# A change to a kernel

A Trainium2 kernel in raw Bass. Each change is traced through the code before it is run; then its result is given, and at the end why.

## The inputs

From the reference program:

~~~python
D_MODEL = 1024
BATCH = 1
SEQ = 512
DEPTH = 2
GRID_W = 64
CTX_LEN = 256
HEAD_DIM = 128
N_HEADS = D_MODEL // HEAD_DIM
N_KV_HEADS = N_HEADS // 4
Q_GROUP = N_HEADS // N_KV_HEADS
Q_BLOCK = 128
ATTN_SCALE = HEAD_DIM ** -0.5
ROPE_THETA = 10000.0
ROPE_PAIRS = HEAD_DIM // 4
CONV_WIDTH = 31
CONV_CH = D_MODEL
POOL_WINDOWS = (2, 4, 8, 16)
POOL_GROUPS = len(POOL_WINDOWS)
POOL_CH = D_MODEL
POOL_GROUP_CH = POOL_CH // POOL_GROUPS
N_BRANCH = 3
D_FF = 2816
FFN_CONV_WIDTH = 3
N_MOD = 6
ATTN_W = N_HEADS * HEAD_DIM
KV_W = N_KV_HEADS * HEAD_DIM
Q_END = ATTN_W
K_END = Q_END + KV_W
V_END = K_END + KV_W
CONV_END = V_END + 2 * CONV_CH
POOL_END = CONV_END + POOL_CH
D_IN = POOL_END + N_BRANCH * D_MODEL
DEEPNORM_ALPHA = (2 * DEPTH) ** 0.25
DEEPNORM_BETA = (8 * DEPTH) ** -0.25
LN_EPS = 1e-5
RMS_EPS = 1e-6
PLE_DIM = 256
EPS = 1e-6
MLA_HEADS = 4
MLA_Q_RANK = 384
MLA_KV_RANK = 256
MLA_NOPE = 128
MLA_ROPE = 64
MLA_V = 128
MLA_WIDTH = MLA_HEADS * MLA_V
GLA_HEADS = 4
def setup_inputs(seed=0):
    out = dict(first_inputs(seed))
    for name, value in second_inputs(seed + 1).items():
        if name != "x":
            out[name + "_2"] = value
    return out
def setup_inputs(seed=0):
    import zlib
    import numpy as np
    out = dict(_drawn_inputs(seed))
    spreads = {}
    factors = {'ctx': 8.0,
     'c_ctx': 5.424,
     'b_ada': 4.355,
     'b_in': 8.0,
     'q_gain': 8.0,
     'k_gain': 8.0,
     'conv_dw_b': 8.0,
     'conv_ln_g': 8.0,
     'conv_ln_b': 8.0,
     'conv_pw_b': 8.0,
     'pool_scale': 6.181,
     'b_out': 7.228,
     'ffn_dw_b': 8.0,
     'ln_mix_2': 2.744,
     'mla_q_norm_2': 8.0,
     'mla_kv_norm_2': 8.0,
     'gla_b_gate_fwd_2': 3.775,
     'gla_b_gate_bwd_2': 3.639,
     'gla_out_norm_2': 5.497,
     'ple_norm_2': 200.0,
     'final_norm_2': 21.588}
    for name, (base, spread) in spreads.items():
        noise = np.random.default_rng([zlib.crc32(name.encode()), seed]).standard_normal(out[name].shape)
        drawn = base * np.exp(spread * noise) if base else spread * noise
        out[name] = jnp.asarray(drawn.astype(out[name].dtype))
    for name, factor in factors.items():
        out[name] = (out[name] * factor).astype(out[name].dtype)
    return out
~~~

## The kernel

This version passes the check below. Parts that the changes do not touch are left out, as marked.

~~~python
import concourse.bass as bass
from concourse import mybir
from contextlib import ExitStack, contextmanager
P = 128
D = 1024
CH = D // P
SEQ, CTX = 512, 256
TOK = SEQ + CTX
LAYERS = 2
HEADS, KV_HEADS, GROUP = 8, 2, 4
TAPS = 31
PAD = TAPS // 2
# ... lines 13 to 33 left out
HALVED = (0,)
# ... lines 35 to 54 left out
for _l in range(LAYERS):
    if _l == 0:
        STAGES += [((_l, "ada"), 0, (0, 0, 0, 1))]
    STAGES += [((_l, "ada_rest"), 0, (0, 0, 1, 1)), ((_l, "conv"), 4, (8, 8, 0, 0)), ((_l, "gate0"), 2, (4, 4, 0, 0)),
               ((_l, "qkv"), 3, (6, 6, 4, 0)), ((_l, "attn"), 0, (16, 16, 32, 16))]
# ... lines 60 to 77 left out
RING, UNIT0, USE = {}, {}, {}
_n, _u = 0, [0] * SLOTS
for _key, _size, _uses in STAGES:
    RING[_key], UNIT0[_key], USE[_key] = _n // SLOTS, _n, list(_u)
# ... lines 82 to 93 left out
def two_blocks(nc, weights, ada_w, pool_w, vec1_d, vec2_d, gla_w_d, x_d, cond_d, ple_d, ple_proj_d, pos_d, consts_d, rope_d,
# ... lines 95 to 98 left out
    with ctx:
# ... lines 100 to 110 left out
        BG = sb("qk_bias", HEADS + KV_HEADS)
        LNG, LNB = sb("ln_mod_gain", CH * 2), sb("ln_mod_bias", CH * 2)
        IDENT, PERM, ONES = sb("ident", P), sb("perm", P), sb("ones", P)
        ONE_OF_HEAD = sb("ones_in_one_column", HEADS + 32)
        FIRST = ONE_OF_HEAD[:, HEADS:HEADS + 32]
        RC = sb("inv_counts", 4 * 16)
        INVF = sb("inv_freq", 1)
        SMALL = sb("small", 40)
# ... lines 119 to 128 left out
        TMP = sb("tmp", 2 * TOK)
# ... lines 130 to 144 left out
        def ada_slot(s, k=0, n=UNIT):
            a = s * UNIT + k
            return AR[:, K0 + a:K0 + a + n] if s < 3 else TMP[:, k:k + n]
# ... lines 148 to 158 left out
        QR = ARENA_N - HEADS * TOK // P
# ... lines 160 to 179 left out
        ROOT, ROOT_Q, ROOT_KV = VEC1T[:, 0:SEQ], VEC1T[:, SEQ:2 * SEQ], TMP[:, SEQ:2 * SEQ]
        STARTS, ROOT_T = TMP[:, 0:SEQ], LNG[:, 0:4]
# ... lines 182 to 187 left out
        def total(d, p):
            return (SMALL[:, 8:24], GB[:, 0:16])[d][:, 8 * p:8 * p + 8]
        def total_exp(d, p, a, b):
            return (SMALL[:, 24:40], GB[:, 16:32])[d][:, 8 * p + a:8 * p + b]
        def gbank(p, a=0, b=512):
            return PS[:, p * 1024 + 512 + a:p * 1024 + 512 + b]
        def half(n):
            return TMP[:, SEQ + n % 2 * SEQ:2 * SEQ + n % 2 * SEQ]
# ... lines 196 to 230 left out
        per_layer = dict(
            qk_bias=1, h_t=0, h_hi=8, h_lo=8, rope_table=16, norm_sq=10, norm_ms=13, norm_done=12, v_mm=1,
            kq_hi=18, kq_lo=18,
            glu=8, taps=CH * TAPS, conv_out=8, attn_s=48, attn_max=48, attn_p=48, attn_t=48, attn_o=24,
# ... lines 235 to 248 left out
        def on(l, name):
            name = name.replace("attn_ctx_", "attn_")
            if (l // LAYERS, name) not in named:
                named[l // LAYERS, name] = sem(f"block{l // LAYERS}_{name}")
            return named[l // LAYERS, name]
# ... lines 254 to 276 left out
        def unit_done(l, st, i, s):
            return (i + RING[l, st]) * SLOTS + s + 1
# ... lines 279 to 300 left out
        def q_root(l, h, m):
            e, g = m % (row_tokens(l) // P), m // (row_tokens(l) // P)
            k = QR + (e * (width(l) // row_tokens(l)) + g) * HEADS + h
# ... lines 304 to 322 left out
        def _(sp):
            sp.dma_start(COND[:, :], cond_d).then_inc(cond_loaded, 16)
            def ada_load(n, slot):
                sp.dma_start(ada_slot(slot), ada_w[bass.ds(n, 1)].rearrange("o p n -> p (o n)"))\
                  .then_inc(ada_landed[slot], 16)
            def unit_load(r, s):
                sp.wait_ge(units_split, r * SLOTS + s - 1)
                sp.dma_start(RAW[:, (s % 2) * UNIT:(s % 2 + 1) * UNIT],
                             weights[bass.ds(r * SLOTS + s, 1)].rearrange("o p n -> p (o n)")).then_inc(raw_landed[s % 2], 16)
            def unit_loads(r0, r1):
                with sp.Fori(r0, r1) as r:
                    for s in range(SLOTS):
                        unit_load(r, s)
            def ada_early_load(i):
                sp.dma_start(ada_early(i), ada_w[i]).then_inc(ada_landed[i // ADA_SLOTS], 16)
            for i in range(ADA_FIRST // 2):
                ada_early_load(i)
            for dst, src in ((VEC1T, vec1_d), (IDENT, consts_d[0]), (PERM, consts_d[1]), (ONES, consts_d[2])):
                sp.dma_start(dst[:, :], src).then_inc(loaded, 16)
            sp.dma_start(RC[:, :], consts_d[3][:, 0:64]).then_inc(loaded, 16)
            for i in range(ADA_FIRST // 2, ADA_FIRST):
                ada_early_load(i)
            for s in range(2):
                sp.dma_start(RAW[:, s * UNIT:(s + 1) * UNIT], weights[s]).then_inc(raw_landed[s], 16)
            sp.wait_ge(on(0, "cond"), 1)
            for k, landed in enumerate((x_half, cond_loaded)):
                part = slice(k * CH // 2 * TOK, (k + 1) * CH // 2 * TOK)
                sp.dma_start(X[:, part], x_d[:, part]).then_inc(landed, 16)
            unit_load(0, 2)
            sp.dma_start(VEC2T[:, :], vec2_d).then_inc(tables_loaded, 16)
            sp.dma_start(MASK[:, :], masks_d).then_inc(tables_loaded, 16)
            with nc.allow_non_contiguous_dma(reason="one value for each partition"):
                sp.dma_start(INVF[:, :], consts_d[3][:, 64:65]).then_inc(tables_loaded, 16)
            first = 0
            for l, st, rounds, n in ADA_LATER:
                if l and st == "conv":
                    unit_load(RING[0, "qkv"], 3)
                    unit_loads(RING[0, "qkv"] + 1, RING[1, "conv"])
                    for s in range(3):
                        unit_load(RING[1, "conv"], s)
                with sp.Fori(0, rounds) as r:
                    for s in range(SLOTS):
                        unit_load(r + (RING[l, st] + (s + 3) // SLOTS), (s + 3) % SLOTS)
                        for a in range(first + s * n, first + (s + 1) * n):
                            sp.wait_ge(on(0, "ada_used"), r * (SLOTS * n // 2) + (a // 2 + ADA_STEPS - 1))
                            if a % ADA_SLOTS == 3:
                                sp.wait_ge(*at_least(l, "h_lo", CH))
                            elif l and a % ADA_SLOTS == 2:
                                sp.wait_ge(*at_least(l, "h_t", 4))
                            elif l:
                                sp.wait_ge(*at_least(0, "ln2_mean", 2))
                            ada_load(r * (SLOTS * n) + (ADA_FIRST + a), a % ADA_SLOTS)
                first += rounds * SLOTS * n
            unit_load(RING[1, "qkv"], 3)
            sp.wait_ge(on(0, "ada_used"), 6 * ADA_STEPS)
            sp.dma_start(GLA_W[:, :], gla_w_d).then_inc(tables_loaded, 16)
            unit_loads(RING[1, "qkv"] + 1, ROUNDS)
            pieces = ((0, 2), (2, 4), (4, 6), (6, 7), (7, 8))
            for c0, c1 in pieces:
                sp.wait_ge(*at_least(2 * LAYERS, "y", c1))
                sp.dma_start(out[:, c0:c1, :], X[:, :].rearrange("p (c t) -> p c t", c=CH)[:, c0:c1, 0:SEQ]).then_inc(stored, 16)
            sp.wait_ge(stored, 2 * 16 + len(pieces) * 16)
            sp.wait_ge(*at_least(0, "x_saved", 32))
        @block.gpsimd
        def _(pool):
            def low_half(r, s):
                raw, w = RAW[:, (s % 2) * UNIT:(s % 2 + 1) * UNIT], slice(s * UNIT, (s + 1) * UNIT)
                pool.wait_ge(hi_done, r * SLOTS + s + 1)
                pool.sem_inc(paced[1], 1)
                nc.gpsimd.tensor_tensor(WL[:, w], raw, WH[:, w].bitcast(f32), ALU.subtract).then_inc(units_split, 1)
            def low_halves(r0, r1):
                pool.wait_ge(units_split, r0 * SLOTS)
                with loop(pool, r1 - r0) as r:
                    for s in range(SLOTS):
                        low_half(r + r0, s)
            def attention_lows(l):
                for h in range(KV_HEADS):
                    pool.wait_ge(*at_least(l, "kq_hi", h + 1))
                    nc.gpsimd.tensor_tensor(key_half(WL, h), AR[:, K0 + h * TOK:K0 + (h + 1) * TOK], key_half(WH, h).bitcast(f32),
                                            ALU.subtract).then_inc(on(l, "kq_lo"), 1)
                for m in range(2 * HEADS):
# ... lines 404 to 415 stand in the diff
        def _(pe):
            def linear(l, st, rounds, sp_, kt=CH, hi=XH, lo=XL, ready=None, ahead=None, behind=None, within=None, by_chunk=False, tb=0,
                       four=None, order=range(SLOTS)):
                def tile(i, s, a, b):
                    if four == "slots":
                        return ps(s, a, b)
                    if four == "banks":
                        return ps(s % 2, s // 2 * 512 + a, s // 2 * 512 + b)
                    return ps(tb + s % 2, a, b)
                def start(i, s):
                    pe.wait_ge(units_split, unit_done(l, st, i, s))
                    if four == "slots":
                        pe.wait_ge(tile_free[s], taken(l, st, s, i))
                    elif four == "banks":
                        pe.wait_ge(tile_free[s % 2], taken(l, st, s % 2, max(use(i, s) - 1, 0)))
                    else:
                        pe.wait_ge(tile_free[tb + s % 2], taken(l, st, tb + s % 2, use(i, s)))
                def single(i, s):
                    if ahead:
                        ahead(i * SLOTS + s)
                    start(i, s)
                    if by_chunk and i * SLOTS + s == CH - 1:
                        return unit_by_chunk(l, s, tb + s % 2, sp_).then_inc(units_used, 1)
                    unit(s, lambda a, b: tile(i, s, a, b), sp_, kt, hi, lo, within if within and i * SLOTS + s == CH - 1 else None).then_inc(units_used, 1)
                    if behind:
                        behind(i * SLOTS + s)
                def first_pair():
                    start(0, 0)
                    start(0, 1)
                    for k in range(kt):
                        for n, s in ORDER_OF_PAIR[k == kt - 1]:
                            w, act = ((WH, hi), (WL, hi), (WH, lo))[n]
                            if n != 1 and s == 0:
                                pe.wait_ge(*at_least(l, ready[n // 2][0], ready[n // 2][1] + k + 1))
                            for o, a, b in sp_:
                                last = nc.tensor.matmul(ps(tb + s, o, o + b - a), w[:, s * UNIT + k * P:s * UNIT + (k + 1) * P],
                                                        act[:, k * TOK + a:k * TOK + b],
                                                        start=(n == 0 and k == 0), stop=(n == 2 and k == kt - 1))
                            if n == 2 and k == kt - 1:
                                last.then_inc(units_used, 1)
                def first_four():
                    together = kt - (3 if len(sp_) > 1 else 2)
                    def products_of(s, n, k):
                        w, act = ((WH, hi), (WL, hi), (WH, lo))[n]
                        if n != 1 and s == 0:
                            pe.wait_ge(*at_least(l, ready[n // 2][0], ready[n // 2][1] + k + 1))
                        for o, a, b in sp_:
                            last = nc.tensor.matmul(tile(0, s, o, o + b - a), w[:, s * UNIT + k * P:s * UNIT + (k + 1) * P],
                                                    act[:, k * TOK + a:k * TOK + b],
                                                    start=(n == 0 and k == 0), stop=(n == 2 and k == kt - 1))
                        return last
                    for k in range(together):
                        for n in range(3):
                            for s in order if k == 0 else range(SLOTS):
                                if k == 0 and n == 0:
                                    start(0, s)
                                products_of(s, n, k)
                    for s in range(SLOTS):
                        for k in range(together, kt):
                            for n in range(3):
                                last = products_of(s, n, k)
                        last.then_inc(units_used, 1)
                    if ahead:
                        for s in range(SLOTS):
                            ahead(s)
                if ready:
                    if four:
                        first_four()
                    else:
                        first_pair()
                        for s in range(2, SLOTS):
                            single(0, s)
                    if behind or ahead:
                        for i in range(1, rounds):
                            for s in range(SLOTS):
                                single(i, s)
                    else:
                        with loop(pe, rounds - 1) as j:
                            for s in range(SLOTS):
                                single(j + 1, s)
                elif ahead:
# ... lines 497 to 588 left out
            def attention(l, st, n, nk, scores, values):
# ... lines 590 to 592 left out
                def t_tile(it):
                    pe.wait_ge(*at_least(l, st + "_p", it + 1))
                    pe.wait_ge(tile_free[2], taken(l, st, 2, it))
                    for k in range(nk):
                        last = nc.tensor.transpose(ps(2, k * P, (k + 1) * P), TMP[:, it % 2 * TOK + k * P:it % 2 * TOK + (k + 1) * P],
# ... lines 598 to 693 left out
            def head_norm(l, j):
                c, t = j - KV_HEADS, j % 2
                pe.wait_ge(*at_least(l, "norm_sq", j + 1))
                if j <= KV_HEADS:
                    pe.wait_ge(tile_free[2], taken(l, "qkv", 2, j))
                if j < KV_HEADS:
                    last = channel_sum(2, TMP[:, t * TOK:(t + 1) * TOK], BOTH, True, True)
                else:
                    n = row_tokens(l)
                    for g in range(width(l) // n):
                        last = nc.tensor.matmul(PS[32 * g:32 * g + 32, 2048:2048 + n], ONE_OF_HEAD[:, HEADS - c:HEADS - c + 32],
                                                TMP[:, t * TOK + g * n:t * TOK + (g + 1) * n], start=(c == 0), stop=(c == HEADS - 1))
                last.then_inc(on(l, "norm_ms"), 1)
            def query_rows_turned(l):
                pe.wait_ge(tile_free[2], taken(l, "qkv", 2, KV_HEADS + 1))
                n, groups = row_tokens(l), width(l) // row_tokens(l)
                for e in range(n // P):
                    last = nc.tensor.matmul(ps(2, 512 + e * groups * HEADS, 512 + (e + 1) * groups * HEADS)
                                            .rearrange("p (g h) -> p g h", g=groups),
                                            AR[0:32 * groups, RIN + e * P:RIN + (e + 1) * P],
                                            IDENT[0:32 * groups, 0:32 * groups].rearrange("p (g x) -> p g x", g=groups)[:, :, 0:HEADS],
                                            start=True, stop=True)
                last.then_inc(on(l, "norm_ms"), 1)
            def block1(l):
# ... lines 718 to 731 left out
                for j in range(KV_HEADS + HEADS):
                    pe.wait_ge(units_split, unit_done(l, "qkv", j // SLOTS, j % SLOTS))
                    pe.wait_ge(tile_free[j % 2], taken(l, "qkv", j % 2, j // 2))
# ... lines 735 to 741 left out
                pe.wait_ge(units_split, unit_done(l, "qkv", 2, 3))
                for t in range(TOK // P):
                    if t % 4 == 0:
                        pe.wait_ge(tile_free[t // 4], taken(l, "qkv", t // 4, 5))
# ... lines 746 to 752 left out
                    if t == 2:
                        head_norm(l, KV_HEADS + HEADS - 1)
# ... lines 755 to 758 left out
                def heads(st, q0, nq, keys):
                    nk, k0 = len(keys), keys[0] * P
                    def scores(it):
# ... lines 762 to 764 left out
                        if st == "attn" and l in HALVED:
# ... lines 766 to 781 left out
                    attention(l, st, HEADS * nq, nk, scores, values)
# ... lines 783 to 1133 left out
        def _(act):
            def tmp(u, n):
                return TMP[:, u * TOK:u * TOK + n]
# ... lines 1137 to 1144 left out
            def refill(l, st, i, s):
                weight_hi(i + (RING[l, st] + 1), s)
# ... lines 1147 to 1156 left out
            def modulated_hi(l, nm, sp_, between=None):
                def chunk(i, u):
                    act.wait_ge(*at_least(l, nm + "_t", i * 2 + u + 1))
                    act.sem_inc(paced[0], 1)
                    for j, (a, b) in enumerate(sp_):
                        last = nc.scalar.activation(at(XH, (i * 2 + u) * TOK + a, b - a), TMP[:, u * TOK + a:u * TOK + b],
# ... lines 1163 to 1232 left out
            def attention(l, st, n, nk, root, copy_out, also):
                def exponential(it):
# ... lines 1235 to 1237 left out
                    nc.scalar.activation(tmp(it % 2, nk * P), ps(it % 2, 0, nk * P), ACT.Exp, bias=SMALL[:, it % 2:it % 2 + 1],
                                         scale=root(it), accum_out=SMALL[:, 2 + it % 2:3 + it % 2]).then_inc(tile_free[it % 2], 1)
# ... lines 1240 to 1276 left out
            def block1(l):
# ... lines 1278 to 1322 left out
                def head(j):
                    c, t, w = (j + HEADS if j < KV_HEADS else j - KV_HEADS), j % 2, TOK if j < KV_HEADS else W
                    dst, gain = (K0 + j * TOK, "k_gain") if j < KV_HEADS else (Q0 + c * TOK, "q_gain")
                    act.wait_ge(units_used, unit_done(l, "qkv", j // SLOTS, j % SLOTS))
# ... lines 1327 to 1331 left out
                    if j < 2 * SLOTS or l not in HALVED:
                        refill(l, "qkv", j // SLOTS, j % SLOTS)
# ... lines 1334 to 1336 left out
                for j in range(KV_HEADS + HEADS):
# ... lines 1338 to 1341 left out
                if l in HALVED:
# ... lines 1343 to 1346 left out
                act.wait_ge(*at_least(l, "norm_ms", KV_HEADS + HEADS + 2))
                n, rows = row_tokens(l), W // row_tokens(l) * 32
                nc.scalar.activation(AR[0:rows, RIN:RIN + n], PS[0:rows, 2048:2048 + n], ACT.Copy).then_inc(tile_free[2], 1)
                act.wait_ge(*at_least(l, "norm_ms", KV_HEADS + HEADS + 1 + 2))
                nc.scalar.activation(AR[:, QR:QR + HEADS * (W // P)], ps(2, 512, 512 + HEADS * (W // P)), ACT.Sqrt, bias=Q_EPS).then_inc(tile_free[2], 1)
                if l == 0:
                    act.wait_ge(*at_least(l, "norm_done", KV_HEADS + HEADS + 2))
                for s, n in enumerate((1024, 512)):
                    if s == 0:
                        act.wait_ge(*at_least(l, "v_mm", 1))
                    else:
                        act.wait_ge(units_used, unit_done(l, "qkv", 2, 3))
                    v = ps(s, 0, n).rearrange("p (k c) -> p k c", c=256) if l else ps(s, 0, n)
                    nc.scalar.activation(value_tiles(l, 4 * s, n // 256), v, ACT.Copy).then_inc(tile_free[s], 1)
                if l not in HALVED:
                    for s in (2, 3):
                        refill(l, "qkv", 2, s)
                def heads(st, q0, nq, nk, also=None):
# ... lines 1365 to 1368 left out
                    attention(l, st, HEADS * nq, nk, lambda it: q_root(l, it // nq, q0 // P + it % nq), copy_out, also)
                def next_query(it):
                    if it % 2 == 0 and it // 2 + 2 < 2 * HEADS:
                        query_hi(l, it // 2 + 2)
                    if it >= 4 * HEADS - 2:
                        act.wait_ge(*at_least(l, "attn_s", 4 * HEADS))
                        refill(l, "qkv", 2, it - (4 * HEADS - 2))
                nc.scalar.preload_act_table_set("natural_log_exp_and_others")
                act.drain()
                heads("attn", 0, 4, 6, next_query if l in HALVED else None)
                if l == 0:
                    heads("attn_ctx", SEQ, 2, 2)
                if l in HALVED:
                    for s in (2, 3):
                        refill(l, "qkv", 2, s)
# ... lines 1384 to 1542 left out
            def block2(l):
# ... lines 1544 to 1717 left out
                def exponential(it):
# ... lines 1719 to 1721 left out
                    nc.scalar.activation(half(it), score_tile(it), ACT.Exp, bias=SMALL[:, it % 2:it % 2 + 1],
                                         scale=MLA_SCALE, accum_out=SMALL[:, 2 + it % 2:3 + it % 2]).then_inc(tile_free[score_slot(it)], 1)
# ... lines 1724 to 1812 left out
        def _(dve):
            V = nc.vector
            def tmp(u, n):
                return TMP[:, u * TOK:u * TOK + n]
# ... lines 1817 to 1860 left out
            def modulated(l, nm, sp_, between):
                r = LN1_R if nm == "h2" else LN_R
                for i in range(CH // 2):
                    between(i)
                    dve.drain()
                    for u in range(2):
                        for j, (a, b) in enumerate(sp_):
                            last = V.scalar_tensor_tensor(TMP[:, u * TOK + a:u * TOK + b], at(X, (i * 2 + u) * TOK + a, b - a),
                                                          at(LNG, i * 4 + (2 * u + j), 1), AR[:, r + a:r + b], ALU.mult, ALU.mult)
                        last.then_inc(on(l, nm + "_t"), 1)
                    for u in range(2):
                        dve.wait_ge(*at_least(l, nm + "_hi", i * 2 + u + 1))
                        for j, (a, b) in enumerate(sp_):
                            c0 = (i * 2 + u) * TOK + a
                            last = V.scalar_tensor_tensor(at(XL, c0, b - a), TMP[:, u * TOK + a:u * TOK + b],
# ... lines 1876 to 1895 left out
                sums = AR[:, SUM:SUM + W]
                def x_(c):
                    return X[:, c * TOK:c * TOK + W]
                def pivoted(c):
                    return V.scalar_tensor_tensor(x_(c), ps(pivot, 0, W), -2.0 / D, x_(c), ALU.mult, ALU.add)
                for j in range(4):
                    residual(l, st, gate, tb, j).then_inc(tile_free[tb + j % 2], 1)
                    dve.drain()
                    if j:
                        V.tensor_tensor(sums, x_(0) if j == 1 else sums, x_(j), ALU.add)
                dve.drain().then_inc(on(l, nm + "_summed"), 1)
                if l == 0 and nm == "ln1":
                    for k in range(2):
                        ple_low(k, GL[:, k * 1024:(k + 1) * 1024], AR[:, PLE_RAW + k * 1024:PLE_RAW + (k + 1) * 1024], GH[:, k * 1024:(k + 1) * 1024])
                residual(l, st, gate, tb, 4).then_inc(tile_free[tb], 1)
                dve.drain()
                dve.wait_ge(*at_least(l, nm + "_mean", 1))
                for c in range(5):
                    pivoted(c).then_inc(on(l, nm + "_centered"), 1)
                for c in (5, 6, 7):
                    pivoted(c)
                dve.drain().then_inc(tile_free[pivot], 1)
                for j in (5, 6):
                    residual(l, st, gate, tb, j).then_inc(on(l, nm + "_centered"), 1)
                    dve.drain().then_inc(tile_free[tb + j % 2], 1)
                    V.tensor_tensor(sums, x_(4) if j == 5 else sums, x_(j), ALU.add)
                dve.drain().then_inc(on(l, nm + "_summed"), 1)
                residual(l, st, gate, tb, 7).then_inc(on(l, nm + "_centered"), 1)
                dve.drain().then_inc(tile_free[tb + 1], 1)
            def recentered(l, nm, tb, c, n=TOK):
                if c == 0:
                    dve.wait_ge(*at_least(l, nm + "_root", 1))
                dve.wait_ge(*at_least(l, nm + "_sq", c + 1))
                n = min(n, width(l))
                x = X[:, c * TOK:c * TOK + n]
                V.tensor_tensor(x, x, AR[:, LN_M:LN_M + n], ALU.add)
            def variance(l, nm, tb, dst):
                W, sq = width(l), 3 - tb
                r = AR[:, dst:dst + W]
                dve.wait_ge(*at_least(l, nm + "_root", 2))
                dve.wait_ge(*at_least(l, nm + "_sq_used", CH))
                V.scalar_tensor_tensor(r, ps(sq, 0, W), 1.0 / D, r, ALU.mult, ALU.subtract).then_inc(on(l, nm + "_root"), 1)
                dve.drain().then_inc(tile_free[sq], 1)
            def normalized(l, nm, tb, dst, n=TOK):
                variance(l, nm, tb, dst)
                for c in range(2):
                    recentered(l, nm, tb, c, n)
                dve.wait_ge(*at_least(l, nm + "_root", 4))
            def recentered_pair(l, nm, tb, i, n=TOK):
                for c in (2 * i, 2 * i + 1) if i else ():
                    recentered(l, nm, tb, c, n)
            def context_scaled(c):
                x = X[:, c * TOK + SEQ:(c + 1) * TOK]
                V.tensor_tensor(x, x, AR[:, LN_M + SEQ:LN_M + TOK], ALU.add)
                dve.drain()
                V.scalar_tensor_tensor(x, x, at(LNG, 2 * c + 1, 1), AR[:, LN_R + SEQ:LN_R + TOK], ALU.mult, ALU.mult).then_inc(on(1, "h_t"), 1)
            def context_lo(c):
                a, b = c * TOK + SEQ, (c + 1) * TOK
                dve.wait_ge(*at_least(1, "h_hi", CH + c + 1))
                V.scalar_tensor_tensor(XL[:, a:b], X[:, a:b], at(LNB, 2 * c + 1, 1), XH[:, a:b].bitcast(f32), ALU.add, ALU.subtract)\
                    .then_inc(on(1, "h_lo"), 1)
            def modulation(l, m0, m1):
                n = (m1 - m0) * CH
                a = mod(l, m0, 0, 0)
                V.tensor_tensor(streams(MOD, a, 2 * n), streams(PS, ADA_PS + a, 2 * n),
                                v1(l, "b_ada", m0 * CH, n).unsqueeze(2).to_broadcast([P, n, 2]), ALU.add)
                dve.drain()
                for m in (1, 4):
                    if m0 <= m < m1:
                        a = mod(l, m, 0, 0)
                        V.tensor_scalar(MOD[:, a:a + 2 * CH], MOD[:, a:a + 2 * CH], 1.0, None, ALU.add)
                if m0 <= 2 < m1:
                    V.tensor_tensor(streams(GB, l * 2 * CH, 2 * CH), streams(MOD, mod(l, 2, 0, 0), 2 * CH),
                                    v1(l, "b_out", 0, CH).unsqueeze(2).to_broadcast([P, CH, 2]), ALU.mult)
            def attention(l, st, n, nk, root, also=None):
                def maximum(it):
                    dve.wait_ge(*at_least(l, st + "_s", it + 1))
                    V.tensor_reduce(SMALL[:, 4 + it % 2:5 + it % 2], ps(it % 2, 0, nk * P), AX.X, ALU.max)
                    dve.drain()
                    V.tensor_scalar(SMALL[:, it % 2:it % 2 + 1], SMALL[:, 4 + it % 2:5 + it % 2], root(it), -1.0, ALU.mult, ALU.mult)\
# ... lines 1976 to 1982 stand in the diff
                maximum(0)
                maximum(1)
                for it in range(n):
                    normalized(it)
                    if it + 2 < n:
                        maximum(it + 2)
                    if also:
                        also(it)
            def glu(l, c):
                dve.wait_ge(tile_free[0], emptied(l, "conv", 0, c))
                dve.wait_ge(tile_free[1], emptied(l, "conv", 1, c))
                a, n = c * TOK, width(l)
                V.tensor_tensor(X[:, a:a + n], AR[:, Q0 + a:Q0 + a + n], AR[:, B0 + a:B0 + a + n], ALU.mult).then_inc(on(l, "glu"), 1)
            def conv_taps(l, first, n):
                W = width(l)
                m_ = W + (PAD if l == 0 else 0)
                for c, j in (divmod(k, TAPS) for k in range(first, min(first + n, CH * TAPS))):
                    x0 = c * TOK
                    if j == 0:
                        dve.wait_ge(*at_least(l, "glu", c + 1))
                        dve.drain()
                        for m, (a, b) in enumerate(spans(l)):
                            p0 = CONV_IN + PAD + a + m * PAD
                            V.tensor_copy(AR[:, p0:p0 + b - a], X[:, x0 + a:x0 + b])
                        dve.drain()
                    elif j > 1:
                        dve.wait_ge(*at_least(l, "taps", c * TAPS + j - 1))
                    w = v1(l, "dw_w", c * TAPS + j)
                    if j % 2 == 0:
                        src, acc = AR[:, CONV_IN + j:CONV_IN + j + m_], AR[:, CONV_SUM:CONV_SUM + m_]
                        if j == 0:
                            t = V.tensor_scalar(acc, src, w, v1(l, "dw_b", c), ALU.mult, ALU.add)
                        else:
                            t = V.scalar_tensor_tensor(acc, src, w, acc, ALU.mult, ALU.add)
                    else:
                        for m, (a, b) in enumerate(spans(l)):
                            p0 = CONV_IN + j + a + m * PAD
                            src, acc = AR[:, p0:p0 + b - a], X[:, x0 + a:x0 + b]
                            if j == 1:
                                t = V.tensor_scalar(acc, src, w, None, ALU.mult)
                            else:
                                t = V.scalar_tensor_tensor(acc, src, w, acc, ALU.mult, ALU.add)
                    t.then_inc(on(l, "taps"), 1)
                    if j == TAPS - 1:
                        dve.wait_ge(*at_least(l, "taps", (c + 1) * TAPS))
                        for m, (a, b) in enumerate(spans(l)):
                            s0, x = CONV_SUM + a + m * PAD, X[:, x0 + a:x0 + b]
                            last = V.tensor_tensor(x, x, AR[:, s0:s0 + b - a], ALU.add)
                        last.then_inc(on(l, "conv_out"), 1)
                return min(first + n, CH * TAPS)
            def pool_windows(l, W):
                dve.drain()
                V.memset(AR[:, PADB:PADB + TW], 0.0)
                end = 2 * POOL_PAD + W + (POOL_PAD if l == 0 else 0)
                for c in range(CH):
                    g, w = c // 2, POOL_WINDOWS[c // 2]
                    dve.wait_ge(tile_free[c % 2], emptied(l, "u", c % 2, c // 2))
                    dve.drain()
                    places = [(B0 + c * TOK + a, POOL_PAD + a + m * POOL_PAD, b - a) for m, (a, b) in enumerate(spans(l))]
                    for b, p, n in places:
                        V.tensor_copy(AR[:, PADB + p:PADB + p + n], AR[:, b:b + n])
                    cur, n, step, bufs = PADB, end, 1, [ACC0, ACC1]
                    while step < w:
                        dve.drain()
                        V.tensor_tensor(AR[:, bufs[0]:bufs[0] + n - step], AR[:, cur:cur + n - step],
                                        AR[:, cur + step:cur + n], ALU.add)
                        cur, n, step, bufs = bufs[0], n - step, step * 2, bufs[::-1]
                    dve.drain()
                    edge = bufs[0]
                    for m, (b, p, n) in enumerate(places):
                        s = cur + p - w // 2
                        V.scalar_tensor_tensor(AR[:, b:b + n], AR[:, s:s + n], 1.0 / w, AR[:, b:b + n], ALU.mult, ALU.subtract)
                        for e in range(2):
                            s0 = s + e * (n - POOL_PAD)
                            V.tensor_tensor(AR[:, edge + (2 * m + e) * 8:edge + (2 * m + e + 1) * 8], AR[:, s0:s0 + POOL_PAD],
                                            RC[:, g * 16 + e * 8:g * 16 + (e + 1) * 8], ALU.mult)
                    dve.drain()
                    for m, (b, p, n) in enumerate(places):
                        for e in range(2):
                            o = e * (n - POOL_PAD)
# ... lines 2063 to 2065 left out
            def block1(l):
# ... lines 2067 to 2074 left out
                V.tensor_scalar(BG[:, 0:HEADS], v1(l, "b_in", B_Q, HEADS), v1(l, "q_gain"), None, ALU.mult)
                V.tensor_scalar(BG[:, HEADS:HEADS + KV_HEADS], v1(l, "b_in", B_K, KV_HEADS), v1(l, "k_gain"), None, ALU.mult)
# ... lines 2077 to 2079 left out
                if l == 0:
                    dve.wait_ge(x_half, 16)
                    for i in range(CH // 2):
# ... lines 2083 to 2085 left out
                        for u in range(2):
                            for j, (a, b) in enumerate(BOTH):
                                V.tensor_scalar(TMP[:, u * TOK + a:u * TOK + b], at(X, (i * 2 + u) * TOK + a, b - a),
# ... lines 2089 to 2100 left out
                done, unit0 = 0, RING[l, "conv"] * SLOTS + SLOTS
# ... lines 2102 to 2122 left out
                def head_norm(j):
# ... lines 2124 to 2127 left out
                    dve.wait_ge(tile_free[j % 2], emptied(l, "qkv", j % 2, j // 2))
# ... lines 2129 to 2133 left out
                    if j < KV_HEADS:
# ... lines 2135 to 2137 left out
                        dve.wait_ge(tile_free[2], emptied(l, "qkv", 2, j))
                        V.reciprocal(AR[:, r0:r0 + TOK], AR[:, r0:r0 + TOK])
# ... lines 2140 to 2146 left out
                for j in range(KV_HEADS + HEADS):
# ... lines 2148 to 2153 left out
                dve.wait_ge(tile_free[2], emptied(l, "qkv", 2, KV_HEADS + 1))
                roots = AR[:, QR:QR + HEADS * (W // P)]
                V.reciprocal(roots, roots)
                dve.drain()
                attention(l, "attn", 4 * HEADS, 6, lambda it: q_root(l, it // 4, it % 4), more_taps)
                if l == 0:
                    attention(l, "attn_ctx", 2 * HEADS, 2, lambda it: q_root(l, it // 2, 4 + it % 2))
                dve.wait_ge(tile_free[3], emptied(l, "attn_ctx", 3, HEADS - 1) if l == 0 else emptied(l, "attn", 3, 2 * HEADS - 1))
# ... lines 2162 to 2223 left out
                normalized(l, "ln1", 0, LN1_R)
# ... lines 2225 to 2228 left out
                for p, n in enumerate(FF_PARTS):
# ... lines 2230 to 2234 left out
                    if refills:
                        dve.wait_ge(units_split, (RING[l, "up0"] + 1) * SLOTS)
                    with dve.Fori(0, n // 2) as i:
                        for u in range(2):
# ... lines 2239 to 2251 left out
                            if refills:
                                refill_low(i, RING[l, "up0"] + 1, 2 * u)
# ... lines 2254 to 2265 left out
                            if refills:
                                refill_low(i, RING[l, "up0"] + 1, 2 * u + 1)
# ... lines 2268 to 2279 left out
                normalized(l, "ln2", 2, LN_R, SEQ)
# ... lines 2281 to 2292 left out
            def rotation_tables(l):
                two_pi = (6.28125, 0.00193500518798828125, 3.0199159819e-7)
                magic, pi = 12582912.0, 3.14159250259
                ang, k = AR[:, COS2:COS2 + SEQ], TMP[:, 2 * SEQ:3 * SEQ]
# ... lines 2297 to 2323 left out
            def block2(l):
# ... lines 2325 to 2419 left out
                blocks = TMP[:, 2 * SEQ:3 * SEQ].rearrange("p (a b) -> p a b", a=4)
# ... lines 2421 to 2481 left out
                turned = (TMP[:, 2 * SEQ:3 * SEQ], AR[:, GAM:GAM + SEQ], AR[:, GAM + SEQ:GAM + 2 * SEQ])
# ... lines 2483 to 2502 left out
                def maximum(it):
                    dve.wait_ge(*at_least(l, "mla_s", it + 1))
                    V.tensor_reduce(SMALL[:, 4 + it % 2:5 + it % 2], score_tile(it), AX.X, ALU.max)
                    dve.drain()
                    V.tensor_scalar(SMALL[:, it % 2:it % 2 + 1], SMALL[:, 4 + it % 2:5 + it % 2], -MLA_SCALE, None, ALU.mult)\
                        .then_inc(on(l, "mla_max"), 1)
                def normalized(it):
                    dve.wait_ge(tile_free[score_slot(it)], emptied(l, "mla", score_slot(it), it // 4))
                    V.reciprocal(SMALL[:, 6 + it % 2:7 + it % 2], SMALL[:, 2 + it % 2:3 + it % 2])
                    dve.drain()
                    V.tensor_scalar(half(it), half(it), SMALL[:, 6 + it % 2:7 + it % 2], None, ALU.mult).then_inc(on(l, "mla_p"), 1)
# ... lines 2514 to 2527 left out
                for it in range(n):
                    normalized(it)
# ... lines 2530 to 2587 left out
            V.memset(ONE_OF_HEAD[:, 0:HEADS], 0.0)
            V.memset(ONE_OF_HEAD[:, HEADS + 1:HEADS + 32], 0.0)
            V.memset(ONE_OF_HEAD[:, HEADS:HEADS + 1], 1.0)
# ... lines 2591 to 2617 left out
def _weight_stream(np, a):
    out = []
    for l in range(LAYERS):
        w = _units(np, _halves_of_heads(np, a["w_in"][l], HEADS + KV_HEADS, 1))
# ... lines 2622 to 2653 left out
def kernel(**inputs):
# ... lines 2655 to 2658 left out
    turned = {"b_in": _halves_of_heads(np, a["b_in"], HEADS + KV_HEADS, 1),
# ... lines 2660 to 2710 left out
~~~

## The check

Each version is built for the chip and then run in the instruction-level simulator with its race detector on. The run must end, and the outputs must be finite and agree with the reference within bounds. A version can fail by a data race, a semaphore race, a deadlock, NaN or inf, wrong values, a read of memory that it has not written, or a refusal by the build. The simulator fills memory that was never written with NaN and refuses most reads of bytes that still belong to an earlier tile.

## Change 1, to the kernel above

~~~diff
--- before.py
+++ after.py
@@ -404,12 +404,16 @@
                     pool.wait_ge(*at_least(l, "kq_hi", KV_HEADS + m + 1))
                     nc.gpsimd.tensor_tensor(query_half(WL, m), queries(m), query_half(WH, m).bitcast(f32),
                                             ALU.subtract).then_inc(on(l, "kq_lo"), 1)
+            def normalized(l, it):
+                pool.wait_ge(on(l, "attn_r"), it + 1)
+                p = TMP[:, it % 2 * TOK:(it % 2 + 1) * TOK]
+                nc.gpsimd.tensor_scalar(p, p, SMALL[:, 6 + it % 2:7 + it % 2], None, ALU.mult).then_inc(on(l, "attn_p"), 1)
             low_halves(RING[0, "qkv"] + 1, RING[0, "u"])
             attention_lows(0)
             low_halves(RING[0, "u"], RING[1, "conv"] + 1)
             low_halves(RING[1, "qkv"] + 1, RING[1, "u"])
-            if 1 in HALVED:
-                attention_lows(1)
+            for it in range(4 * HEADS):
+                normalized(1, it)
             low_halves(RING[1, "u"], RING[1, "up0"] + 1)
             low_halves(RING[1, "up0"] + 1 + FF_PARTS[0] // 2, ROUNDS)
         @block.tensor
@@ -1976,7 +1980,9 @@
                         .then_inc(on(l, st + "_max"), 1)
                 def normalized(it):
                     dve.wait_ge(tile_free[it % 2], emptied(l, st, it % 2, it // 2))
-                    V.reciprocal(SMALL[:, 6 + it % 2:7 + it % 2], SMALL[:, 2 + it % 2:3 + it % 2])
+                    r = V.reciprocal(SMALL[:, 6 + it % 2:7 + it % 2], SMALL[:, 2 + it % 2:3 + it % 2])
+                    if l:
+                        return r.then_inc(on(l, "attn_r"), 1)
                     dve.drain()
                     V.tensor_scalar(tmp(it % 2, nk * P), tmp(it % 2, nk * P), SMALL[:, 6 + it % 2:7 + it % 2], None, ALU.mult)\
                         .then_inc(on(l, st + "_p"), 1)
~~~

### Trace

1. The diff, hunk by hunk.
 - Pool gains `normalized(l, it)`. It waits on the new semaphore `attn_r`, scales `TMP[:, it % 2 * TOK ...]` by `SMALL[:, 6 + it % 2]`, and increments `attn_p`.
 - In the Pool stream, the dead `if 1 in HALVED: attention_lows(1)` becomes 32 calls of `normalized(1, it)`. They sit between `low_halves(RING[1, "qkv"] + 1, RING[1, "u"])` and `low_halves(RING[1, "u"], RING[1, "up0"] + 1)`.
 - In DVE `normalized`, for l = 1 the reciprocal increments `attn_r` and returns. The drain and the scaling are skipped.

2. Operands and counts. All tensors are in SBUF and the scalar is [P, 1]; no PSUM reaches GpSimd. For layer 1, n = 4 * 8 = 32 and nk = 6, so nk * P = 768 = TOK, the width the Pool touches. Layer 0 takes the `l` false branch and never increments `attn_r`, so absolute waits 1..32 match 32 increments. Layer 0 gives `attn_p` 32 + 16 = 48, the `attn_p=48` constant; layer 1 adds 32 from the Pool. These counts close.

3. Does the Pool read finished data? Exponential(it) increments `tile_free[it % 2]`, DVE waits for `emptied(...)`, and its reciprocal carries `attn_r`, which the Pool awaits. That increment is on the producing instruction, so both TMP and the reciprocal are covered. The removed drain protected only the removed scaling. `maximum(it + 2)` writes columns 4 + it % 2 and it % 2, not 6 + it % 2.

4. Can reciprocal(it + 2) overwrite column 6 + it % 2 under the Pool? It needs exponential(it + 2), which overwrites TMP half it % 2. The waits of that exponential are left out; PE reads the half only after `at_least(l, st + "_p", it + 1)`. Whether the exponential waits for those transposes is not printed, so this stays unproved but is not the deciding matter.

5. The place in the Pool stream. Which round is `RING[1, "u"]`? qkv has size 3, and attn has size 0. Call the round U. `refill(l, st, i, s)` is `weight_hi(i + (RING[l, st] + 1), s)`, so `refill(1, "qkv", 2, s)` fills round RING qkv + 3. Is this U, given that the stages after attn are left out? Layer 0 tests it: the Pool runs `low_halves(RING[0, "qkv"] + 1, RING[0, "u"])` before `attention_lows(0)`. ACT's refills with i = 2 in layer 0 come at it = 30, 31 and after the heads. If u began later than qkv + 3, the passing Pool would wait for those refills before making the query and key lows that attention uses. So U = RING qkv + 3, and the same stages are laid out for layer 1.

6. ACT's order in layer 1, with `HALVED = (0,)`. `if j < 2 * SLOTS or l not in HALVED` gives refills for j = 8, 9, that is units 4U and 4U + 1. After the value copies, `if l not in HALVED: for s in (2, 3): refill(l, "qkv", 2, s)` handles units 4U + 2 and 4U + 3. Only afterwards comes `heads("attn", 0, 4, 6, ...)`, with the exponentials.

7. What does unit 4U + 2 need? SP's `unit_load(U, 2)` first executes `sp.wait_ge(units_split, r * SLOTS + s - 1)`, hence units_split >= 4U + 1. That requires the low half of unit 4U. RAW has two buffers, and unit 4U + 2 takes buffer 0, still holding unit 4U until its subtraction. The body of `weight_hi` is left out, but the high part is made from RAW and needs `raw_landed` for this load.

8. Who gives the increment 4U + 1? The Pool: `low_half` ends with `.then_inc(units_split, 1)`. Before the new loop the Pool stops at the end of round U - 1, so units_split reaches 4U. Unit 4U belongs to `low_halves(RING[1, "u"], ...)`, now after all 32 normalizations. Could DVE do it? Its printed `refill_low` calls concern `RING[l, "up0"] + 1`, a later range, which the Pool's last two ranges leave out.

9. First trip of the new loop: `pool.wait_ge(on(l, "attn_r"), 1)`. DVE reaches reciprocal(0) only after `dve.wait_ge(tile_free[0], emptied(1, "attn", 0, 0))`, given by ACT's exponential(0). ACT is before it, at `refill(1, "qkv", 2, 2)`. The chain is: ACT waits for RAW unit 4U + 2, SP waits for units_split 4U + 1, Pool waits for attn_r 1, DVE waits for ACT. It is a cycle on every schedule. In the passing code the Pool went straight from round U - 1 into round U, and the load was released.

10. The remaining places: DVE's final `tile_free[3]` wait in attention orders later TMP reuse through PE and ACT. Nothing there is reached before the cycle. Units 4U and 4U + 1 still load, since their waits are 4U - 1 and 4U.

11. Ranking: the cycle of step 9 is certain, and met before the first layer 1 exponential. The open overwrite question of step 4 lies later. The forecast is a hang in layer 1 just before attention, with SP, ACT, DVE and Pool waiting on each other.

Verdict before the run: it deadlocks (chance of passing: 4 in 100).

### Result

The version deadlocked.

~~~text
DeadlockException: Deadlock detected!
simulate(): machine quiescent with 27 timeline(s) still parked — deadlock:
  core 0 I-17207: parked on SemWait { wait: SyncWait { sync_type: semaphore, id: 104, ant_name: Some("raw_landed0"), wait_mode: sem_ge_imm, wait_value: Some(1472), wait_reg: None }, receive_overhead_ns: 4 }
  core 0 I-22463: parked on SemWait { wait: SyncWait { sync_type: semaphore, id: 112, ant_name: Some("tile_free0"), wait_mode: sem_ge_imm, wait_value: Some(101), wait_reg: None }, receive_overhead_ns: 7 }
  core 0 I-25029: parked on SemWait { wait: SyncWait { sync_type: semaphore, id: 110, ant_name: Some("units_split"), wait_mode: sem_ge_reg, wait_value: None, wait_reg: Some("SP_tmp_629") }, receive_overhead_ns: 0 }
  core 0 I-801: parked on SemWait { wait: SyncWait { sync_type: semaphore, id: 133, ant_name: Some("block0_attn_r"), wait_mode: sem_ge_imm, wait_value: Some(1), wait_reg: None }, receive_overhead_ns: 35 }
[cut]
~~~

## Trying a fix

Step 9 found it: `block0_attn_r` 1 is the Pool's wait, `raw_landed0` 1472 = 16 * 92 is ACT's for unit 182, and `units_split` is SP's register wait, U being 45. The repair splits round U before the normalizations; the message is cut.

~~~diff
--- before.py
+++ after.py
@@ -413,7 +413,8 @@
             low_halves(RING[0, "u"], RING[1, "conv"] + 1)
             low_halves(RING[1, "qkv"] + 1, RING[1, "u"])
+            low_halves(RING[1, "u"], RING[1, "u"] + 1)
             for it in range(4 * HEADS):
                 normalized(1, it)
-            low_halves(RING[1, "u"], RING[1, "up0"] + 1)
+            low_halves(RING[1, "u"] + 1, RING[1, "up0"] + 1)
             low_halves(RING[1, "up0"] + 1 + FF_PARTS[0] // 2, ROUNDS)
         @block.tensor
~~~

ACT's four refills of round U now get their low halves before the Pool waits for `attn_r`, so the exponentials can start. No printed ACT refill in layer 1 attention asks for round U + 1. The ranges still cover every round once. The open risk is step 4: the left-out wait of the exponential must cover the transposes; likely it does through `attn_t`. A one-round `loop` is a smaller risk. Chance of passing: 85 in 100.

The patched version passed the check.

The pass confirms that releasing round U before the Pool's first `attn_r` wait cures the fault. All 32 normalizations stay on the Pool, so nothing of the change is given up. Low halves from round U + 1 on still queue behind them. The statement before the run that the ranges cover every round once holds only for the rounds that the Pool had before: its printed ranges still leave out the rounds up to `RING[0, "qkv"]`, `RING[1, "conv"] + 1` to `RING[1, "qkv"]` and the first `FF_PARTS[0] // 2` rounds from `RING[1, "up0"] + 1`. That the `raw_landed0` wait is ACT's rests on the left-out `weight_hi`, as does step 4's cover on the exponential's left-out waits; the patched version was not run on a chip.

## Why change 1 failed

The rule comes from the code: in one in-order instruction stream, a blocked wait holds back every later increment. Before the change the Pool went straight on into round U, with no wait on attention between the rounds. A chip would hang too: the Trainium skill's page on debugging hangs lists an unsatisfiable set of semaphore waits as a cause (not run).

The trace in hindsight. The cause was reached; steps 7 to 9 decided it, and they hold. Recounted: 32 + 16 = 48 for layer 0's `attn_p`, 32 for layer 1, and waits 4U - 1, 4U, 4U + 1 for the loads of units 4U, 4U + 1 and 4U + 2.

Step 5 inferred U from layer 0 although some `STAGES` lines are left out; unit 182 = 4 * 45 + 2 and the passing repair agree with it. Step 7 assumed the wait in the left-out `weight_hi`; the parked `raw_landed0` wait agrees. Step 10's statement on later TMP reuse rested on left-out lines.

Step 4's doubt, whether TMP half it % 2 and column 6 + it % 2 can be overwritten early, concerns lines that the patched version leaves as they were. The race detector's pass settles it for the simulator only.

To carry over. When a wait on another engine's progress is put into a stream that also frees load buffers, list the loads that engine must see before it gives the awaited increment, and check that every release those loads need from this stream comes before the new wait.
